# A change to a kernel

A Trainium2 kernel in raw Bass. Each change is traced through the code before it is run; then its result is given, and at the end why.

## The inputs

From the reference program:

~~~python
D_MODEL = 1024
BATCH = 1
SEQ = 512
DEPTH = 1
GRID_W = 64
N_Q_HEADS = 16
N_KV_HEADS = 4
HEAD_DIM = 64
ROPE_THETA = 10000.0
Q_BLOCK = 128
SSD_EXPAND = 2
D_INNER = SSD_EXPAND * D_MODEL
SSD_HEAD_DIM = 64
N_SSD_HEADS = D_INNER // SSD_HEAD_DIM
N_SSD_GROUPS = 4
D_STATE = 128
D_CONV = 5
CHUNK = 128
D_FF = 4 * D_MODEL
EPS = 1e-6
ATTN_Q_DIM = N_Q_HEADS * HEAD_DIM
ATTN_KV_DIM = N_KV_HEADS * HEAD_DIM
CONV_DIM = D_INNER + 2 * N_SSD_GROUPS * D_STATE
D_IN_PROJ = ATTN_Q_DIM + 2 * ATTN_KV_DIM + CONV_DIM + D_INNER + 2 * N_SSD_HEADS + 2 * D_MODEL
DEPTH_2 = 2
N_A = max(1, DEPTH_2 // 2)
N_B = DEPTH_2 - N_A
D_RNN = 1280
RNN_BLOCKS = 10
RNN_BW = D_RNN // RNN_BLOCKS
CONV_WIDTH = 4
LRU_C = 8.0
N_HEADS = 8
QK_NOPE = 128
QK_ROPE = 64
V_DIM = 128
KV_RANK = 256
Q_RANK = 384
ATTN_SCALE = (QK_NOPE + QK_ROPE) ** -0.5
_drawn_inputs = setup_inputs
def setup_inputs(seed=0):
    out = dict(first_inputs(seed))
    for name, value in second_inputs(seed + 1).items():
        if name != "x":
            out[name + "_2"] = value
    return out
def setup_inputs(seed=0):
    import zlib
    import numpy as np
    out = dict(_drawn_inputs(seed))
    spreads = {}
    factors = {'norm1_w': 8.0,
     'norm2_w': 5.822,
     'q_norm_w': 8.0,
     'k_norm_w': 8.0,
     'conv_b': 8.0,
     'ssd_D': 8.0,
     'ssd_norm_w': 8.0,
     'norm_a_2': 4.027,
     'b_rg_2': 8.0,
     'b_ig_2': 8.0,
     'norm_kv_2': 8.0,
     'kv_norm_2': 8.0,
     'norm_b_2': 8.0,
     'q_norm_2': 8.0,
     'final_norm_2': 2.839}
    for name, (base, spread) in spreads.items():
        noise = np.random.default_rng([zlib.crc32(name.encode()), seed]).standard_normal(out[name].shape)
        drawn = base * np.exp(spread * noise) if base else spread * noise
        out[name] = __import__('jax').numpy.asarray(drawn.astype(out[name].dtype))
    for name, factor in factors.items():
        out[name] = (out[name] * factor).astype(out[name].dtype)
    return out
~~~

## The kernel

This version passes the check below. Parts that the changes do not touch are left out, as marked.

~~~python
from contextlib import ExitStack
import concourse.bass as bass
from concourse import mybir
F32 = mybir.dt.float32
F32R = mybir.dt.float32r
BF16 = mybir.dt.bfloat16
ALU = mybir.AluOpType
ACT = mybir.ActivationFunctionType
AX = mybir.AxisListType.X
P = 128
D_MODEL, SEQ = 1024, 512
N_Q, N_KV, HD = 16, 4, 64
# ... lines 13 to 21 left out
NCH = SEQ // P
# ... lines 23 to 196 left out
        elif _k < POOLED.get(_name, 0):
            _p += _k > 0
            SQ_USED.append(("pool", max(_p, POOL_AT[_name] + 1)))
        else:
            _s += 1
            SQ_USED.append(("pe", _s))
    SUM_AT[_name] = _s
ADA_W = 2 * D_MODEL
ADA_G = 3
HALF_W = ADA_W // 2
ROW_GROUPS = 4
SUM_GROUPS = 4
ROW_W = HALF_W // ROW_GROUPS
PART_W = HALF_W // 4
PART_KT = PART_W // P
N_PARTS = 4
SWAP = [i ^ 16 for i in range(32)]
def slab_of(name):
    return TILES[name][1] // BPS
LAST_IN_BANK0 = [n for n in TILES if BANK_OF[n][0] == 0 and n in QK_AT or n == ("ga", N_EARLY - 2) and BANK_OF[n][0] == 0][-1]
LAST_TILE = {}
for _name in TILES:
    _, _at, _b = TILES[_name]
    for _s in range(_at // BPS, (_at + _b - 1) // BPS + 1):
        LAST_TILE[_s] = TILES[_name][0]
class Steps:
    def __init__(self, eng, sem):
        self.eng, self.sem, self.n = eng, sem, 0
    def __call__(self, ins):
        ins.then_inc(self.sem, 1)
        self.n += 1
    def settle(self, behind=0):
        self.eng.wait_ge(self.sem, self.n - behind)
def build(nc, d):
    with ExitStack() as ctx:
        stack = [ctx]
        def sb(name, shape, dt=F32):
            return stack[-1].enter_context(nc.sbuf_tensor(name, shape, dt))
        def sem(name):
            return ctx.enter_context(nc.semaphore(name))
        class Arena:
            def __enter__(self):
                stack.append(ExitStack())
                return self
            def __exit__(self, *e):
                stack.pop().close()
        raw = [sb(f"w_raw{b}", [P, SLAB]) for b in range(RAW_RING)]
        whi = [sb(f"w_hi{b}", [P, SLAB], F32R) for b in range(RING)]
        wlo = [sb(f"w_lo{b}", [P, SLAB], F32R) for b in range(RING)]
        xF = sb("x_stream", [P, KT, SEQ])
# ... lines 247 to 256 stand in the diff
        std, rstd, rs_ssd = sb("std", [P, SEQ]), sb("rstd", [P, SEQ]), sb("rstd_ssd", [P, SEQ])
        roots = sb("roots_by_token", [P, NCH * len(TOKEN_NORMS)])
        ident, trif, trib, ones, blk64 = (cst[:, i * P:(i + 1) * P] for i in range(5))
        identb, mask_kq, mask_qk = (cstb[:, i * P:(i + 1) * P] for i in range(3))
        def col(name, i=0, n=1):
            a = PCOL[name][0] + i
            return prm[:, a:a + n]
        modc, gain1, gain2 = small[:, 0:48], small[:, 48:56], small[:, 56:64]
        csl, cth, eps = small[:, 64:72], small[:, 72:80], small[:, 80:81]
# ... lines 266 to 272 stand in the diff
            with Arena():
                piece = [sb(f"ada_piece{b}", [P, 2, HALF_W]) for b in range(KT)]
            with Arena():
                csB = sb("cs_rows", [P, 4, SEQ])
                Ex = sb("C_decayed", [P, 4, SEQ])
                Dm = sb("M", [P, 4, SEQ])
                XS = [sb(n, [P, NCH, P]) for n in ("X_state_f", "X_state_b", "X_tok")]
                BF = [sb(f"B_feat{b}", [P, SEQ]) for b in range(2)]
                CF = [sb(f"C_feat{b}", [P, SEQ]) for b in range(2)]
                BT = sb("B_tok", [P, NCH, P])
                prev = sb("states", [P, 2, 3, P])
                xsF = [sb(f"x_feat{b}", [P, SEQ]) for b in range(2)]
                R2 = 2 * N_SSD
                dtT, csT, aT, wS, decB, dtw = (sb(n, [P, NCH, R2]) for n in ("dt", "cs", "a", "dt_decay", "chunk_decay",
                                                                              "dt_work"))
                dtx = sb("dt_work2", [P, NCH, R2])
                lnT, lnCs = dtx, sb("log_dt_minus_cs", [P, NCH, R2])
                dtF = Dm[:, 1, :]
                csF = Dm[0:R2, 0, :]
            with Arena():
                rope1 = sb("rope1_table", [P, 2, SEQ])
                kHL = [sb(f"k_hi_over_lo{g}", [P, SEQ], F32R) for g in range(N_KV)]
                kH = [sb(f"k_hi{g}", [HD + 1, SEQ], F32R) for g in range(N_KV)]
                qHH = [sb(f"q_hi_twice{b}", [P, SEQ], F32R) for b in range(Q_RING)]
                qL = [sb(f"q_lo{b}", [HD + 1, SEQ], F32R) for b in range(Q_RING)]
                vv = sb("v_and_ones", [P, NCH, N_KV, HD + 1])
                PT = sb("probs", [P, NCH, SEQ])
                inv_den = [sb(f"inverse_sum{b}", [P, NCH]) for b in range(2)]
                qF = sb("q_full", [P, QT, SEQ])
                std_last = sq_sum
            with Arena():
                cH, cL = sb("c_hi", [P, KT, SEQ], F32R), sb("c_lo", [P, KT, SEQ], F32R)
                piece2 = [sb(f"ada2_piece{b}", [P, ADA_W]) for b in range(2)]
                acc2 = [sb(f"ada2_acc{b}", [P, ADA_W]) for b in range(2)]
        with Arena():
            xacc = [sb(f"xb_conv{b}", [P, SEQ]) for b in range(XB)]
            xH = [sb(f"xb_hi{b}", [P, SEQ], F32R) for b in range(XB)]
            xL = [sb(f"xb_lo{b}", [P, SEQ], F32R) for b in range(XB)]
            t2 = sb("tanh_half_log_a", [P, RT, SEQ])
            xbi = sb("gated_x", [P, RT, SEQ])
            yH = [sb(f"y_hi{b}", [P, SEQ], F32R) for b in range(RT - KT)]
            yL = [sb(f"y_lo{b}", [P, SEQ], F32R) for b in range(RT - KT)]
            root_v = [sb(f"root{b}", [P, SEQ]) for b in range(2)]
            sil = [sb(f"gate_silu{b}", [P, SEQ]) for b in range(2)]
            yF = sb("y_full", [P, SEQ])
        with Arena():
# ... lines 319 to 332 left out
        bank = [ctx.enter_context(nc.psum_tensor(f"bank{i}", [P, SEQ], F32)) for i in range(8)]
        PST = CB = bank[2]
        XT, STF, STB, YP = bank[3:7]
        M, S, OP, DEN = bank[3:5], bank[5:7], bank[7], bank[4]
# ... lines 337 to 343 left out
        ROW, OQ, OT = bank[0], (bank[7], bank[1]), bank[2]
# ... lines 345 to 363 left out
        hiA, hiB, hiC, hiY, hiK, hiX = (sem(f"hi_{n}") for n in "ABCYKX")
        rdyA, rdyB, rdyC, rdyY, rdyK, rdyX = (sem(f"ready_{n}") for n in "ABCYKX")
        dt_turned = sem("dt_turned")
        sp_x, sp_e = sem("softplus_arg"), sem("softplus_exp")
        a_ready, cs_done, cs_ev, tot_e, cs_sb, cs_dram = (sem(n) for n in ("dt_a", "cs_psum", "cs_tok", "decay_arg",
                                                                           "cs_rows_sb", "cs_rows_dram"))
        wdec, decb = sem("decay_state"), sem("decay_chunk")
        dt_floor, ln_ready, lncs_ready, raw_exp, exp_masked, x_kept = (sem(n) for n in (
            "dt_floor", "log_dt", "log_dt_minus_cs", "exponents", "exponents_masked", "x_by_token"))
        csb_in, e_ready, ed_ready = sem("cs_in"), sem("C_decay"), sem("M_exp")
        conv_th, conv_done, z_th = sem("conv_tanh"), sem("conv_done"), sem("z_tanh")
        xt_done, xs_sc, bt_done, bt_ev, cb_done = (sem(n) for n in ("x_turned", "x_scaled", "B_turned", "B_tok",
                                                                           "CB_psum"))
        m_ready, ce_ready, st_done, rec_done = sem("M_ready"), sem("CE_ready"), sem("states_psum"), sem("states_run")
        y_done, yz_ready = sem("y_psum"), sem("y_gated")
        k_ready, q_ready, fills = sem("k_ready"), sem("q_ready"), sem("fills")
        swapped, rot_step, rope_done = sem("halves_swapped"), sem("rotation_product"), sem("roped")
        turned = sem("pair_turned")
        qk_done, exp_done, pv_done, o_ev = sem("scores"), sem("probs"), sem("pv"), sem("attn_out")
        mx_done, mx_red, rows_done, row_ready = sem("max_scores"), sem("max_taken"), sem("max_row"), sem("max_row_in_q")
        mrg = sem("merged")
        lam_e, lam_l = sem("lam_exp"), sem("lam_ln")
        c20, rg_th, ig_th, t2_done, xbi_done, s_done, xbs_done = (sem(n) for n in (
            "conv2_first", "rg_tanh", "ig_tanh", "tanh_half", "gated_x", "sqrt_done", "gated_x_scaled"))
        xb_scaled, gt_scaled = sem("xb_scaled"), sem("gt_scaled")
        p_ready, a_exp, am1_done, a_full = (sem(n) for n in ("decay_variance", "decay", "decay_minus_one", "decay_full"))
        g_th = sem("gate_tanh")
        ck_x = sem("c_normed")
        kr_ready, kn_hi, qr_ready, qn_hi, gh_th = (sem(n) for n in (
            "krope", "kn_hi", "qrope", "qn_hi", "gate2_tanh"))
        qk2, exp2, pv2, o2, mxd2, mxr2, rows2, row2, yb = (sem(n) for n in (
            "scores2", "probs2", "pv2", "attn2_out", "max2_scores", "max2_taken", "max2_row", "max2_row_in_q", "attn2_gated"))
        fin_ready = sem("final_ready")
        lat_scaled, gh_scaled = sem("latent_scaled"), sem("gate2_scaled")
        den_added, den_done = sem("probs_added"), sem("denominator")
        rope2_in = sem("rope2_in")
        def wait_tile(eng, name):
            eng.wait_ge(gemm_done, TILES[name][0] + 1)
        def wait_evac(eng, name):
            b, used = BANK_OF[name]
            eng.wait_ge(evac[b], used + 1)
        def gb(name):
            return bank[BANK_OF[name][0]]
        def inc_evac(ins, name):
            ins.then_inc(evac[BANK_OF[name][0]], 1)
        def by_token(norm):
            return roots[:, NCH * ROOT_AT[norm]:NCH * (ROOT_AT[norm] + 1)]
        def r32(ap):
            return ap.bitcast(F32)
        def token_half(half):
            return slice(half * SEQ // 2, (half + 1) * SEQ // 2)
        def roots_of_half(half):
            return by_token("fin")[:, half * NCH // 2:(half + 1) * NCH // 2]
        block = ctx.enter_context(nc.Block())
        @block.sync
        def _(sp):
            for n, dst in (("prm", prm), ("cst", cst), ("cstb", cstb)):
                sp.dma_start(dst[:, :], d[n]).then_inc(s_in, 16)
            for half in range(2):
                k = slice(half * KT // 2, (half + 1) * KT // 2)
                sp.dma_start(xF[:, k, :], d["x"][:, k, :]).then_inc(s_x[half], 16)
            for p in range(KT):
                sp.dma_start(piece[p][:, :, :], d["ada"][p].rearrange("p (k n) -> p k n", k=2)).then_inc(ada_in[p], 16)
                if p == KT // 2:
                    sp.dma_start(raw[0][:, :], d["ws"][0]).then_inc(w_in[0], 16)
            for s in range(1, RAW_RING):
                sp.dma_start(raw[s][:, :], d["ws"][s]).then_inc(w_in[s], 16)
            sp.dma_start(tbc[:, :], d["tb"].partition_broadcast(P)).then_inc(s_rates, 16)
            whole = (N_SLABS - RAW_RING + 1) // RAW_RING * RAW_RING
            with sp.Fori(RAW_RING, whole, RAW_RING) as s0:
                for b in range(RAW_RING):
                    sp.wait_ge(lo_done, s0 + (b - RAW_RING + 1))
                    sp.dma_start(raw[b][:, :], d["ws"][bass.ds(s0 + b, 1)].rearrange("o p n -> (o p) n"))\
                        .then_inc(w_in[b], 16)
            for s in range(whole, N_SLABS):
                sp.wait_ge(lo_done, s - RAW_RING + 1)
                sp.dma_start(raw[s % RAW_RING][:, :], d["ws"][s]).then_inc(w_in[s % RAW_RING], 16)
            out = d["out"].rearrange("k p n -> p k n")
            for half, step in ((0, 2), (1, 1)):
                w = token_half(half)
                for m in range(0, KT, step):
                    sp.wait_ge(fin_ready, half * KT + m + step)
                    sp.dma_start(out[:, m:m + step, w], xF[:, m:m + step, w]).then_inc(s_out, 16)
            sp.wait_ge(s_out, 16 * (KT + KT // 2))
        @block.gpsimd
        def _(pool):
            def fill_attention():
                parts = [(vv[:, :, :, HD:HD + 1], 1.0)]
                parts += [(r32(kH[g][HD:HD + 1, :]), 1.0) for g in range(N_KV)]
                for n, (part, value) in enumerate(parts):
                    nc.gpsimd.memset(part, value).then_inc(fills, 1)
                    pool.wait_ge(fills, n + 1)
            def add_square(norm, k):
                n, step = STAT_AT[norm][0] + k, POOL_AT[norm] + k - 1
                pool.wait_ge(sq_ready, n + 1)
# ... lines 459 to 508 left out
            def fold_low(n):
# ... lines 510 to 512 left out
                nc.gpsimd.tensor_tensor(halves[1][:, :, 1, :], halves[0][:, :, 1, :], r32(halves[1][:, :, 0, :]), ALU.subtract)\
                    .then_inc(lo_done, 1)
            def low(n, done):
                b = n % RING
                pool.wait_ge(hi_done, done)
                nc.gpsimd.tensor_tensor(wlo[b][:, :], raw[n % RAW_RING][:, :], r32(whi[b][:, :]), ALU.subtract)\
# ... lines 519 to 549 left out
        def _(act):
# ... lines 551 to 727 left out
            def max_row(h):
                act.wait_ge(rows_done, h + 1)
                A(qL[h % Q_RING][HD:HD + 1, :], ROW[0:1, :], ACT.Copy, scale=-1.0).then_inc(row_ready, 1)
# ... lines 731 to 804 left out
            for m in range(KT):
                hi_upto(slab_of(("wo", m)) + AHEAD)
                if m == KT - 1:
                    A(small[:, 81:82], eps, ACT.Sqrt)
# ... lines 809 to 863 left out
            def roots(first, count):
# ... lines 865 to 873 left out
                for n in range(first, first + count):
                    A(t2[:, n, :], t2[:, n, :], ACT.Identity, bias=ones[:, 0:1]).then_inc(a_full, 1)
# ... lines 876 to 959 left out
            def max_row2(h):
                act.wait_ge(rows2, h + 1)
                A(qrL[h % 2][QK_ROPE:QK_ROPE + 1, :], M[0][0:1, :], ACT.Copy, scale=-1.0).then_inc(row2, 1)
# ... lines 963 to 1000 left out
            A(small[:, 81:82], eps, ACT.Sqrt)
# ... lines 1002 to 1019 left out
        def _(pe):
# ... lines 1021 to 1086 left out
            def sum_squares(src, first, last):
                for c in range(NCH):
                    ins = mm(PST[:, c:c + 1], src[:, c * P:(c + 1) * P], ones[:, 0:1], start=(first and c == 0),
# ... lines 1090 to 1101 left out
            def qk_stat(name):
# ... lines 1103 to 1108 left out
                mm(PST[:, :], blk64, sq[n % 2][:, :], start=True, stop=True).then_inc(stat_mm, 1)
            def rows(norm):
                pe.wait_ge(rstd_ready, ROOT_AT[norm] + 1)
                r = by_token(norm)
                for c in range(NCH):
                    ins = nc.tensor.transpose(PST[:, c * P:(c + 1) * P], r[:, c:c + 1].broadcast_to([P, P]), ident)
# ... lines 1115 to 1118 left out
            def mod_sums(src, j):
# ... lines 1120 to 1122 left out
                for g in range(SUM_GROUPS):
                    r = slice(g * P // SUM_GROUPS, (g + 1) * P // SUM_GROUPS)
                    ins = mm(ADA[r, :], ones[:, r], src[:, g * SEQ:(g + 1) * SEQ], start=True, stop=True)
                ins.then_inc(mod_sum, 1)
            def turn_sums(j):
                pe.wait_ge(mod_kept, 1 + N_PARTS + j)
                for b in range(NCH):
                    ins = nc.tensor.transpose(ADA[:, b * P:(b + 1) * P], sums_row[:, b * P:(b + 1) * P], ident)
                ins.then_inc(ada_red, 1)
            def scale_piece(p):
                pe.wait_ge(ada_in[p], 16)
                for kk in range(2):
                    k = 2 * p + kk
                    for j in range(ROW_GROUPS):
                        r = slice(j * P // ROW_GROUPS, (j + 1) * P // ROW_GROUPS)
                        ins = mm(SCALE_ROWS[r, 0:ROW_W], csl[:, k:k + 1].broadcast_to([P, P // ROW_GROUPS]),
# ... lines 1139 to 1141 left out
            def shift_part(q):
# ... lines 1143 to 1147 left out
                for k in range(KT):
                    for j in range(PART_KT):
                        r = slice(j * P // PART_KT, (j + 1) * P // PART_KT)
                        ins = mm(SHIFT_ROWS[q % 2][r, 0:P], csl[:, k:k + 1].broadcast_to([P, P // PART_KT]),
                                 part[:, k, j * P:(j + 1) * P], start=(k == 0), stop=(k == KT - 1))
                ins.then_inc(mod_sum, 1)
            def turn_scale():
                pe.wait_ge(mod_kept, 1)
                for b in range(ROW_W // P):
                    ins = nc.tensor.transpose(SCALE_TURNED[:, b * P:(b + 1) * P], scale_rows[:, b * P:(b + 1) * P], ident)
                ins.then_inc(mod_turned, 1)
            def turn_shift(q):
# ... lines 1160 to 1162 left out
                nc.tensor.transpose(shift_turned[q], shift_rows[q], ident).then_inc(mod_turned, 1)
# ... lines 1164 to 1211 left out
            for dd, tri in ((0, trif), (1, trib)):
                r = slice(dd * N_SSD, (dd + 1) * N_SSD)
                mm(by_chunk[:, :, r], tri, aT[:, :, r], start=True, stop=True)
            for c in range(NCH):
                for dd, tri in ((0, trif), (1, trib)):
                    r = slice(dd * N_SSD, (dd + 1) * N_SSD)
                    mm(YP[r, c * P:(c + 1) * P], aT[:, c, r], tri, start=True, stop=True)
            ins = mm(STF[:, 0:NCH * R2], ones, aT[:, :, :].rearrange("p c r -> p (c r)"), start=True, stop=True)
# ... lines 1220 to 1230 left out
            for i in range(PAIRS):
# ... lines 1232 to 1236 left out
                for c in range(NCH):
                    ins = nc.tensor.transpose(XT[:, c * P:(c + 1) * P], xsF[i % 2][:, c * P:(c + 1) * P], ident)
                ins.then_inc(xt_done, 1)
                if pg == 0:
# ... lines 1241 to 1244 left out
                    for c in range(NCH):
                        ins = nc.tensor.transpose(STB[:, c * P:(c + 1) * P], BF[g % 2][:, c * P:(c + 1) * P], ident)
# ... lines 1247 to 1266 left out
                pe.wait_ge(x_kept, i + 1)
                pe.wait_ge(ce_ready, i + 1)
                pe.wait_ge(rec_done, i + 1)
                if i:
                    pe.wait_ge(yz_ready, i)
                halves = [slice(hh * HD, (hh + 1) * HD) for hh in range(2)]
                for c in range(NCH):
                    w = slice(c * P, (c + 1) * P)
                    for hh, hp in enumerate(halves):
                        mm(YP[hp, w], XS[2][:, c, hp], Dm[:, hh, w], start=True, stop=False)
                    if c:
                        for hh, hp in enumerate(halves):
                            ins = mm(YP[hp, w], prev[:, 0, c - 1, hp], Ex[:, hh, w], start=False, stop=(c == NCH - 1))
                    if c < NCH - 1:
                        for hh, hp in enumerate(halves):
                            ins = mm(YP[hp, w], prev[:, 1, c, hp], Ex[:, 2 + hh, w], start=False, stop=True)
                ins.then_inc(y_done, 1)
            pe.wait_ge(nfull, KT)
            for m in range(KT):
                mixer_tile(("so", N_GROUPS - 1, m), mid=(lambda: stat("ssd", PAIRS - 1)) if m == 0 else None)
            W2 = KVT * P
            def value_tiles():
                blk = list(weights(("v", 0)))
                for c in range(NCH):
                    start(("v", c))
                    for k in range(KT):
                        b, o = blk[KVT * k]
                        ins = split_mm(gb(("v", c))[:, 0:W2], aH[:, k, c * P:(c + 1) * P], aL[:, k, c * P:(c + 1) * P],
                                       whi[b][:, o:o + W2], wlo[b][:, o:o + W2], k == 0, k == KT - 1)
                    ins.then_inc(gemm_done, 1)
                    if c == 0:
                        qk_stat(QK[KVT])
            def scores_for_max(h, i):
                n = NCH * h + i
                if i == 0:
                    pe.wait_ge(q_ready, h + 1)
                    pe.wait_ge(k_ready, h // 4 + 1)
                if n >= 2:
                    pe.wait_ge(mx_red, n - 1)
                mm(M[i % 2][:, :], qHH[h % Q_RING][:, i * P:(i + 1) * P], kHL[h // 4][:, :], start=True,
                   stop=True).then_inc(mx_done, 1)
            def row_of_max(h):
                pe.wait_ge(mx_red, NCH * (h + 1))
# ... lines 1310 to 1316 stand in the diff
                if c == 0:
                    pe.wait_ge(row_ready, h + 1)
                    pe.wait_ge(fills, 1 + N_KV)
                n = NCH * h + c
                w = slice(c * P, (c + 1) * P)
                if n >= 2:
                    pe.wait_ge(exp_done, n - 1)
                mm(S[n % 2][:, :], kHL[g][:, w], qHH[b][:, :], start=True, stop=False)
                mm(S[n % 2][:, :], kH[g][:, w], qL[b][:, :], start=False, stop=True).then_inc(qk_done, 1)
            def values(h, c):
                pe.wait_ge(exp_done, NCH * h + c + 1)
                if c == 0 and h >= 2:
                    pe.wait_ge(o_ev, h - 1)
                W = HD + 1
                for i in range(NCH):
                    ins = mm(OQ[h % 2][:, i * W:(i + 1) * W], PT[:, c, i * P:(i + 1) * P], vv[:, c, h // 4, :],
                             start=(c == 0 and i == 0), stop=(c == NCH - 1 and i == NCH - 1))
                ins.then_inc(pv_done, 1)
            def turn_pair(u):
                pe.wait_ge(o_ev, 2 * (u + 1))
                if u:
                    pe.wait_ge(rdyB, PAIRS + u)
                for i in range(NCH):
                    ins = nc.tensor.transpose(OT[:, i * P:(i + 1) * P], t[4 + u % 2][:, i * P:(i + 1) * P], ident)
                ins.then_inc(turned, 1)
            def middle_of(n):
                if n and n != KVT + 1 and QK[n - 1] not in EARLY_IN_QK:
                    qk_stat(QK[n - 1])
                if n + 1 == len(QK):
                    wait_evac(pe, LAST_IN_BANK0)
                    row_of_max(0)
            for n, name in enumerate(QK):
                feature_tile(name, in_a, in_a_lo, mid=lambda: middle_of(n))
                if n == 0:
                    rows("ssd")
                if n == KVT:
                    value_tiles()
                if name in (("q", QT - 3), ("q", QT - 2)):
                    if name[1] == QT - 3:
                        pe.wait_ge(yz_ready, PAIRS)
                    for i in range(2):
                        scores_for_max(0, 2 * (name[1] - (QT - 3)) + i)
                if name == ("q", QT - 3):
# ... lines 1360 to 1457 left out
                    start(("vh", g, c))
                    w = slice(c * P, (c + 1) * P)
                    for k in range(CKT):
                        pe.wait_ge(rdyK, k + 1)
                        b, o = blk[VHEADS * k]
                        ins = split_mm(gb(("vh", g, c))[:, :], ckH[:, k, w], ckL[:, k, w],
                                       whi[b][:, o:o + w4], wlo[b][:, o:o + w4], k == 0, k == CKT - 1)
                    ins.then_inc(gemm_done, 1)
                    if (g, c) == (0, 1):
                        latent_squares(CQT)
            def key_tile(h):
                feature_tile(("kn", h), lambda k: ckH[:, k, :], lambda k: ckL[:, k, :])
            def query_rope_tile(u):
                feature_tile(("qr", u), lambda k: cqH[:, k, :], lambda k: cqL[:, k, :], (rdyK, CKT))
            def query_tile(h):
                feature_tile(("qn", h), lambda k: cqH[:, k, :], lambda k: cqL[:, k, :], (rdyK, CKT))
            def scores_for_max2(h, i):
                n = NCH * h + i
                b = h % 2
                if i == 0:
                    pe.wait_ge(kr_ready, 1)
                    pe.wait_ge(kn_hi, h + 1)
                    if h:
                        pe.wait_ge(qr_ready, h + 1)
                    else:
                        pe.wait_ge(tap_done, FIRST_ROPE + 3)
                    pe.wait_ge(qn_hi, h + 1)
                    if h:
                        pe.wait_ge(row2, h)
                if i == 1 and h >= 2:
                    pe.wait_ge(o2, h - 1)
                if n >= 2:
                    pe.wait_ge(mxr2, n - 1)
                w, keys = slice(i * P, (i + 1) * P), (i + 1) * P
                out = M[i % 2][:, 0:keys]
                mm(out, qnH[b][:, w], knH[b][:, 0:keys], start=True, stop=False)
                if i % 2:
                    before = slice((i - 1) * P, i * P)
                    mm(M[0][:, before], identb, mask_qk, start=False, stop=True).then_inc(mxd2, 1)
                    mm(M[1][:, w], identb, mask_qk, start=False, stop=False)
                ins = mm(out, qrHH[b][:, w], krHL[:, 0:keys], start=False, stop=(i % 2 == 1))
                if i % 2:
                    ins.then_inc(mxd2, 1)
# ... lines 1501 to 1507 stand in the diff
                pe.wait_ge(row2, h + 1)
                pe.wait_ge(qr_ready, h + 1)
                wait_evac(pe, ("kn", h))
                wait_evac(pe, ("qn", h))
                for c in range(NCH):
                    n = NCH * h + c
                    w, q = slice(c * P, (c + 1) * P), slice(c * P, SEQ)
                    if n >= 2:
                        pe.wait_ge(exp2, n - 1)
                    out = S[n % 2][:, q]
                    mm(out, knH[b][:, w], qnH[b][:, q], start=True, stop=False)
                    if c % 2:
                        before = slice((c - 1) * P, c * P)
                        mm(S[0][:, before], identb, mask_kq, start=False, stop=True).then_inc(qk2, 1)
                        mm(S[1][:, w], identb, mask_kq, start=False, stop=False)
                    mm(out, knH[b][:, w], qnL[b][:, q], start=False, stop=False)
                    mm(out, knL[b][:, w], qnH[b][:, q], start=False, stop=False)
                    mm(out, krHL[:, w], qrHH[b][:, q], start=False, stop=False)
                    ins = mm(out, krH[:, w], qrL[b][:, q], start=False, stop=(c % 2 == 1))
                    if c % 2:
                        ins.then_inc(qk2, 1)
            def values2(h, c):
                pe.wait_ge(exp2, NCH * h + c + 1)
                if c == 0 and h:
                    pe.wait_ge(o2, h)
                q = slice(c * P, SEQ)
                mm(OP[:, q], vm[:, c, h % VHEADS, :], PT2[:, c, q], start=(c == 0), stop=(c == NCH - 1)).then_inc(pv2, 1)
            def denominator(h):
                pe.wait_ge(den_added, (NCH - 1) * (h + 1))
                if h + 1 < N_HEADS:
                    pe.wait_ge(mxr2, NCH * (h + 2))
                mm(DEN[:, 0:P], ones, PT2[:, 0, 0:P], start=True, stop=True)
                mm(DEN[:, P:SEQ], ones, den_sum[:, P:SEQ], start=True, stop=True).then_inc(den_done, 1)
            values_tiles(0)
            key_tile(0)
            rows("cq")
            feature_tile(("gh", 0), in_b, in_b_lo)
            query_rope_tile(0)
            query_tile(0)
            def half_of_maxima(h, half):
                for i in (2 * half, 2 * half + 1):
                    scores_for_max2(h, i)
            feature_tile(("gh", 1), in_b, in_b_lo, mid=lambda: half_of_maxima(0, 0))
# ... lines 1551 to 1579 left out
                if (h + 1) % VHEADS == 0 and h + 1 < N_HEADS:
                    values_tiles((h + 1) // VHEADS)
            output_pair(2, KT)
            for m in range(2, KT - 2):
                feature_tile(("ob", m), in_a, in_a_lo)
            def half_tile(name, half, mid):
                w, blocks = token_half(half), TILES[name][2]
                for k, (b, o) in enumerate(weights(name)):
                    ins = split_mm(gb(name)[:, w], whi[b][:, o:o + P], wlo[b][:, o:o + P], in_a(k)[:, w], in_a_lo(k)[:, w],
                                   k == 0, k == blocks - 1)
                    if k == blocks // 2 - 1:
                        mid()
                ins.then_inc(gemm_done, 1)
            def half_sums(src, half, first, last):
                for c in range(NCH // 2):
                    t0 = half * SEQ // 2 + c * P
                    ins = mm(HALF_SUMS[half][:, c:c + 1], src[:, t0:t0 + P], ones[:, 0:1], start=(first and c == 0),
                             stop=(last and c == NCH // 2 - 1))
                return ins
            def half_stat(half, m):
                n0 = STAT_AT["fin"][0]
                if m == KT - 2:
                    pe.wait_ge(sq_added, POOL_AT["fin"] + KT - 3)
                    half_sums(sq_sum, half, True, False)
                pe.wait_ge(sq_ready, n0 + m + 1 + 2 * half)
                half_sums(sq[(n0 + m) % 2], half, False, m == KT - 1).then_inc(stat_mm, 1)
            def half_rows(half):
                pe.wait_ge(rstd_ready, ROOT_AT["fin"] + 1 + half)
                r = roots_of_half(half)
                for c in range(NCH // 2):
                    ins = nc.tensor.transpose(HALF_ROWS[half][:, c * P:(c + 1) * P], r[:, c:c + 1].broadcast_to([P, P]), ident)
                ins.then_inc(rows_ready, 1)
            for m in (KT - 2, KT - 1):
                start(("ob", m))
            half_tile(("ob", KT - 2), 0, lambda: None)
            half_tile(("ob", KT - 1), 0, lambda: half_stat(0, KT - 2))
            half_tile(("ob", KT - 2), 1, lambda: half_stat(0, KT - 1))
            half_rows(0)
            half_tile(("ob", KT - 1), 1, lambda: half_stat(1, KT - 2))
            half_stat(1, KT - 1)
            half_rows(1)
        @block.vector
        def _(ve):
# ... lines 1623 to 1632 stand in the diff
            ve.wait_ge(c_th, 1)
            v(V.tensor_scalar(csl, cth, 0.5, 0.5, ALU.mult, ALU.add))
            v.settle()
            V.tensor_tensor(csl, csl, col("c", 0, KT), ALU.mult).then_inc(c_ready, 1)
            ve.wait_ge(c_ready, 1)
            def ada_add(p, into):
                k = p % KT
                src = piece2[p % 2]
                ve.wait_ge(ada2_in[p % 2], 16 * ((p - KT) // 2 + 1))
                if k == 0:
                    V.tensor_scalar(into[:, :], src[:, :], csl[:, 0:1], None, ALU.mult).then_inc(ada_acc, 1)
                else:
                    ve.wait_ge(ada_acc, p - KT)
                    V.scalar_tensor_tensor(into[:, :], src[:, :], csl[:, k:k + 1], into[:, :], ALU.mult,
                                           ALU.add).then_inc(ada_acc, 1)
            def ada_finish(j):
                ve.wait_ge(ada_red, j)
                w = slice(2 * KT * j, 2 * KT * (j + 1))
                sums = ADA[:, :].rearrange("p (b g r) -> p g b r", b=NCH, g=SUM_GROUPS)[:, :, :, 0]
                V.tensor_tensor(modc[:, w].rearrange("p (g b) -> p g b", g=SUM_GROUPS), sums,
                                col("bada", 2 * KT * j, 2 * KT).rearrange("p (g b) -> p g b", g=SUM_GROUPS), ALU.add)\
                    .then_inc(mod_ready, 1)
                ve.wait_ge(mod_ready, j)
            def inverse(norm):
                ve.wait_ge(std_ready, ROOT_AT[norm] + 1)
                V.reciprocal(by_token(norm), by_token(norm)).then_inc(rstd_ready, 1)
            def wait_rows(norm):
                ve.wait_ge(rows_ready, ROOT_AT[norm] + 1)
            def norm_split(n0, gain, hi, lo, hi_sem, hi0, rdy, shift=None):
                def low(k):
                    ve.wait_ge(hi_sem, hi0 + k + 1)
                    if shift is None:
                        ins = V.tensor_tensor(lo[:, k, :], t[k % 2][:, :], r32(hi[:, k, :]), ALU.subtract)
                    else:
                        ins = V.scalar_tensor_tensor(lo[:, k, :], t[k % 2][:, :], shift(k), r32(hi[:, k, :]), ALU.add,
                                                     ALU.subtract)
                    ins.then_inc(rdy, 1)
                for k in range(KT):
                    if k >= 2:
                        low(k - 2)
                        ve.wait_ge(rdy, hi0 + k - 1)
                    V.scalar_tensor_tensor(t[k % 2][:, :], xF[:, k, :], gain(k), PST[:, :], ALU.mult, ALU.mult)\
                        .then_inc(nfull, 1)
# ... lines 1676 to 1678 left out
            def gain_low(norm, k, lo, hi, hi_sem, hi0, rdy):
                ve.wait_ge(hi_sem, hi0 + k + 1)
                V.scalar_tensor_tensor(lo[:, k, :], xF[:, k, :], col(norm, k), r32(hi[:, k, :]), ALU.mult, ALU.subtract)\
# ... lines 1682 to 1704 left out
            def low_a(k):
                ve.wait_ge(nfull, k + 1)
                ve.wait_ge(hiA, k + 1)
                V.scalar_tensor_tensor(aL[:, k, :], xF[:, k, :], modc[:, k:k + 1], r32(aH[:, k, :]), ALU.add, ALU.subtract)\
# ... lines 1709 to 1711 left out
            v.settle()
# ... lines 1713 to 1729 left out
            def log1p(e, z, z2, p, inv):
                v(V.tensor_scalar(inv, e, 2.0, None, ALU.add))
                v.settle()
                v(V.reciprocal(inv, inv))
                v.settle()
                v(V.scalar_tensor_tensor(z, e, 2.0, inv, ALU.mult, ALU.mult))
                v.settle()
                v(V.scalar_tensor_tensor(z2, z, 0.25, z, ALU.mult, ALU.mult))
                v.settle()
                v(V.tensor_scalar(p, z2, 1.0 / (2 * LOG_TERMS + 1), None, ALU.mult))
                v.settle()
                for k in range(LOG_TERMS - 1, 0, -1):
                    v(V.scalar_tensor_tensor(p, p, 1.0 / (2 * k + 1), z2, ALU.add, ALU.mult))
                    v.settle()
                v(V.scalar_tensor_tensor(p, p, 1.0, z, ALU.add, ALU.mult))
                v.settle()
            def conv_taps(name):
# ... lines 1747 to 1750 left out
                else:
# ... lines 1752 to 1754 left out
                    v.settle()
                for n, j in enumerate((0, 1, 3, 4)):
# ... lines 1757 to 1761 left out
                    if n < 3:
                        v(ins)
                        v.settle()
# ... lines 1765 to 1779 left out
            bias = tbc[:, None, 0:R2].broadcast_to([P, NCH, R2])
# ... lines 1781 to 1787 left out
            for c in halves:
                v.settle(0 if c.start else 1)
                V.scalar_tensor_tensor(dtw[:, c, :], x_arg[:, c, :], -1.0, dtT[:, c, :], ALU.mult, ALU.min).then_inc(sp_x, 1)
            def log1p_by_halves(e, z, z_kept, z2, p, inv):
                def both(op, ready=lambda half: v.settle(1)):
# ... lines 1793 to 1805 left out
            for c in halves:
                v.settle(1)
                v(V.scalar_tensor_tensor(x_arg[:, c, :], x_arg[:, c, :], 0.0, wS[:, c, :], ALU.max, ALU.add))
            ve.wait_ge(sp_e, 3)
            for c in halves:
                v.settle(0 if c.start else 1)
                V.scalar_tensor_tensor(aT[:, c, :], x_arg[:, c, :], -1.0, tbc[:, None, R2:2 * R2].broadcast_to([P, NCH // 2, R2]),
# ... lines 1813 to 1820 left out
            v.settle()
# ... lines 1822 to 1830 left out
            v.settle()
# ... lines 1832 to 1840 left out
            def gated_low(i):
                ve.wait_ge(hiB, i + 1)
                ve.wait_ge(yz_ready, i + 1)
                V.scalar_tensor_tensor(bL[:, i % KT, :], t_yz[i % 2], w05[:, i:i + 1], r32(bH[:, i % KT, :]), ALU.mult,
                                       ALU.subtract).then_inc(rdyB, 1)
            for i in range(PAIRS):
# ... lines 1847 to 1851 left out
                for n, (buf, tab, dd) in enumerate(((XS[0], wS, 0), (XS[1], wS, 1))):
                    h0 = dd * N_SSD + 2 * i
                    ins = V.tensor_tensor(buf[:, :, :].rearrange("p c (h d) -> p c h d", h=2), xt,
                                          tab[:, :, h0:h0 + 2, None].broadcast_to([P, NCH, 2, HD]), ALU.mult)
# ... lines 1856 to 1859 left out
                V.tensor_tensor(Ex[:, :, :], Ex[:, :, :], CF[g % 2][:, None, :].broadcast_to([P, 4, SEQ]), ALU.mult)\
# ... lines 1861 to 1867 left out
                for n in (1, 2):
                    v.settle()
# ... lines 1870 to 1889 left out
                V.tensor_tensor(Dm[:, 0:2, :], Dm[:, 0:2, :], CB[:, None, :].broadcast_to([P, 2, SEQ]), ALU.mult)\
# ... lines 1891 to 1909 left out
                v.settle()
# ... lines 1911 to 1918 left out
            def rotated(name):
                ve.wait_ge(rot_step, 2 * (QK_AT[name] + 1))
                v(V.tensor_tensor(t[3][:, :], t[3][:, :], t[2][:, :], ALU.add))
                v.settle()
# ... lines 1923 to 1930 left out
            def turn_k(j):
# ... lines 1932 to 1934 left out
                for hh in range(2):
# ... lines 1936 to 1940 left out
                    else:
                        v(ins)
                        v.settle()
                    v(V.tensor_copy(kHL[g][0:HD, :], t[2][0:HD, :]))
                    v(V.tensor_copy(kH[g][0:HD, :], t[2][0:HD, :]))
                    v.settle()
                    V.tensor_tensor(kHL[g][HD:P, :], t[2][0:HD, :], r32(kHL[g][0:HD, :]), ALU.subtract).then_inc(k_ready, 1)
# ... lines 1948 to 1952 left out
            def split_q(h):
# ... lines 1954 to 1959 left out
                v.settle()
                V.tensor_tensor(qL[b][0:HD, :], qF[own, u, :], r32(qHH[b][own, :]), ALU.subtract).then_inc(q_ready, 1)
            def share(h):
# ... lines 1963 to 1970 left out
                v.settle()
                V.tensor_tensor(out, o[:, :, 0:HD], inv[:, :, None].broadcast_to([P, NCH, HD]), ALU.mult).then_inc(o_ev, 1)
            def split_pair(u):
                ve.wait_ge(hiB, PAIRS + u + 1)
                V.tensor_tensor(bL[:, u, :], OT[:, :], r32(bH[:, u, :]), ALU.subtract).then_inc(rdyB, 1)
            def max_of(h, i):
# ... lines 1977 to 1979 left out
                V.tensor_reduce(mx[h % 2][:, i:i + 1], M[i % 2][:, :], AX, ALU.max).then_inc(mx_red, 1)
# ... lines 1981 to 2016 left out
            for m in range(KT):
# ... lines 2018 to 2020 left out
                v.settle()
# ... lines 2022 to 2031 left out
                v.settle()
# ... lines 2033 to 2035 left out
                V.scalar_tensor_tensor(cL[:, m, :], out[:, :], 0.5, r32(cH[:, m, :]), ALU.mult, ALU.subtract)\
# ... lines 2037 to 2050 left out
            v.settle()
# ... lines 2052 to 2055 left out
            def recurrence_rates():
# ... lines 2057 to 2060 left out
                v.settle()
                v(V.tensor_scalar(nsp2, e, 4.0, None, ALU.mult))
                V.tensor_scalar(nsp, e, 2.0, None, ALU.mult).then_inc(lam_e, 1)
            for f in range(FQ):
                if f == 1:
                    recurrence_rates()
                for m in range(KT):
# ... lines 2068 to 2071 left out
                    v.settle()
                    ve.wait_ge(hiB, 24 + n + 1)
                    V.tensor_tensor(bL[:, m, :], full[:, :], r32(bH[:, m, :]), ALU.subtract).then_inc(rdyB, 1)
# ... lines 2075 to 2098 left out
            def conv_taps2(n):
                name, out = ("xb", n), xacc[n % XB]
                ve.wait_ge(c20, n + 1)
                for j in range(3):
# ... lines 2103 to 2105 left out
                    if j < 2:
                        v(ins)
                        v.settle()
                    else:
                        inc_evac(ins, name)
            def conv_low(n):
# ... lines 2112 to 2115 left out
                V.tensor_tensor(xL[n % XB][:, :], xacc[n % XB][:, :], r32(xH[n % XB][:, :]), ALU.subtract).then_inc(rdyX, 1)
# ... lines 2117 to 2128 left out
            def gate_y(n):
# ... lines 2130 to 2132 left out
                v.settle()
                inc_evac(V.tensor_tensor(yF[:, :], gb(name)[:, :], xbi[:, n, :], ALU.mult), name)
            def y_low(n):
# ... lines 2136 to 2142 left out
                V.scalar_tensor_tensor(lo, yF[:, :], 0.5, r32(hi), ALU.mult, ALU.subtract).then_inc(rdy, 1)
# ... lines 2144 to 2195 left out
            v(V.memset(r32(krH[QK_ROPE:QK_ROPE + 1, :]), 1.0))
            def compress(norm, gain, n0, tiles, lo):
                def low(i):
                    ve.wait_ge(hiK, n0 + i + 1)
                    hi = (ckH if lo is ckL else cqH)[:, i, :]
                    V.tensor_tensor(lo[:, i, :], t[i % 2][:, :], r32(hi), ALU.subtract).then_inc(rdyK, 1)
# ... lines 2202 to 2212 left out
            def turn_halves(rows):
                v.settle()
                v(V.stream_shuffle(turned_q[rows, :], t[1][rows, :], SWAP))
                v.settle()
# ... lines 2217 to 2222 left out
            def rope_key():
                ve.wait_ge(rope2_in, 32)
                ve.wait_ge(rdyK, CKT)
                v.settle()
# ... lines 2227 to 2229 left out
                v.settle()
                v(V.tensor_copy(krHL[0:R, :], t[0][0:R, :]))
                v(V.tensor_copy(krH[0:R, :], t[0][0:R, :]))
                v.settle()
                V.tensor_tensor(krHL[R:P, :], t[0][0:R, :], r32(krHL[0:R, :]), ALU.subtract).then_inc(kr_ready, 1)
                ve.wait_ge(kr_ready, 1)
            def rope_queries(u):
# ... lines 2237 to 2242 left out
                if u:
                    v(ins)
                    v.settle()
# ... lines 2246 to 2257 left out
            def key_low(h):
                b = h % 2
                ve.wait_ge(kn_hi, h + 1)
                inc_evac(V.tensor_tensor(knL[b][:, :], gb(("kn", h))[:, :], r32(knH[b][:, :]), ALU.subtract), ("kn", h))
            def query_low(h):
                b = h % 2
                ve.wait_ge(qn_hi, h + 1)
                inc_evac(V.tensor_tensor(qnL[b][:, :], gb(("qn", h))[:, :], r32(qnH[b][:, :]), ALU.subtract), ("qn", h))
            def query_rope(h):
# ... lines 2267 to 2273 left out
                v.settle()
                V.tensor_tensor(qrL[b][0:R, :], t[0][own, :], r32(qrHH[b][own, :]), ALU.subtract).then_inc(qr_ready, 1)
            def first_query_rope_low():
                ve.wait_ge(tap_done, FIRST_ROPE + 3)
                V.tensor_tensor(qrL[0][0:R, :], t[0][0:R, :], r32(qrHH[0][0:R, :]), ALU.subtract).then_inc(qr_ready, 1)
            def max2_of(h, which=range(NCH)):
                for i in which:
# ... lines 2281 to 2283 left out
                    V.tensor_reduce(mx[h % 2][:, i:i + 1], M[i % 2][:, 0:(i + 1) * P], AX, ALU.max).then_inc(mxr2, 1)
# ... lines 2285 to 2288 left out
            def split_head(h):
                ve.wait_ge(hiA, 4 * KT + h + 1)
                V.scalar_tensor_tensor(aL[:, h, :], t[2][:, :], 0.5, r32(aH[:, h, :]), ALU.mult, ALU.subtract)\
# ... lines 2292 to 2303 left out
            for h in range(N_HEADS):
# ... lines 2305 to 2321 left out
                v.settle()
# ... lines 2323 to 2353 left out
def kernel(x, c, w_ada, b_ada, norm1_w, norm2_w, w_in, q_norm_w, k_norm_w, conv_w, conv_b, A_log, dt_bias, ssd_D,
# ... lines 2355 to 2418 left out
    cst = np.concatenate([r == s, r <= s, r >= s, np.ones((P, P)), blk], axis=1).astype(f32)
# ... lines 2420 to 2438 left out
    inputs = {
        "prm": prm, "cst": cst, "cstb": cstb, "ws": stream, "rope1": rope1, "rope2": rope2,
# ... lines 2441 to 2452 left out
~~~

## The check

Each version is built for the chip and then run in the instruction-level simulator with its race detector on. The run must end, and the outputs must be finite and agree with the reference within bounds. A version can fail by a data race, a semaphore race, a deadlock, NaN or inf, wrong values, a read of memory that it has not written, or a refusal by the build. The simulator fills memory that was never written with NaN and refuses most reads of bytes that still belong to an earlier tile.

## Change 1, to the kernel above

~~~diff
--- before.py
+++ after.py
@@ -247,10 +247,12 @@
         aH, aL = sb("a_hi", [P, KT, SEQ], F32R), sb("a_lo", [P, KT, SEQ], F32R)
         bH, bL = sb("b_hi", [P, KT, SEQ], F32R), sb("b_lo", [P, KT, SEQ], F32R)
         prm = sb("params", [P, N_PRM])
-        cst = sb("consts", [P, 5 * P])
+        with Arena():
+            cst = sb("consts", [P, 5 * P])
+        ident_r, cst_rest = sb("identity_rounded", [P, P], F32R), sb("consts_behind", [P, 4 * P])
         cstb = sb("consts_bf16", [P, 3 * P], BF16)
         tbc = sb("dt_bias_and_A_log", [P, 4 * N_SSD])
-        small = sb("small", [P, 320])
+        small = sb("small", [P, 312])
         t = [sb(f"tmp{i}", [P, SEQ]) for i in range(6)]
         sq = [sb(f"sq{i}", [P, SEQ]) for i in range(2)]
         sq_sum = sb("square_sum", [P, SEQ])
@@ -266,7 +268,8 @@
         w05, cwh, hbr = small[:, 82:98], small[:, 98:242], small[:, 242:262]
         nsp, lt = small[:, 262:272], small[:, 272:312]
         nsp2 = lt[:, 0:RT]
-        mx = [small[:, 312:316], small[:, 316:320]]
+        maxima = sb("maxima", [P, 2 * NCH], F32R)
+        mx = [maxima[:, 0:NCH], maxima[:, NCH:2 * NCH]]
         with Arena():
             ga_early = sb("gates_early", [P, N_EARLY, SEQ])
             fold = ga_early[:, N_EARLY - 1, 0:FOLDED]
@@ -1310,7 +1313,7 @@
                 if h:
                     pe.wait_ge(row_ready, h)
                 for i in range(NCH):
-                    ins = nc.tensor.transpose(ROW[:, i * P:(i + 1) * P], mx[h % 2][:, i:i + 1].broadcast_to([P, P]), ident)
+                    ins = mm(ROW[0:1, i * P:(i + 1) * P], mx[h % 2][:, i:i + 1], ident_r[:, :], start=True, stop=True)
                 ins.then_inc(rows_done, 1)
             def scores(h, c):
                 g, b = h // 4, h % Q_RING
@@ -1501,7 +1504,7 @@
             def row_of_max2(h):
                 pe.wait_ge(mxr2, NCH * (h + 1))
                 for i in range(NCH):
-                    ins = nc.tensor.transpose(M[0][:, i * P:(i + 1) * P], mx[h % 2][:, i:i + 1].broadcast_to([P, P]), ident)
+                    ins = mm(M[0][0:1, i * P:(i + 1) * P], mx[h % 2][:, i:i + 1], ident_r[:, :], start=True, stop=True)
                 ins.then_inc(rows2, 1)
             def scores2(h):
                 b = h % 2
@@ -1623,10 +1626,12 @@
             v = Steps(ve, v_step)
             V = nc.vector
             ve.wait_ge(s_in, 48)
+            v(V.tensor_copy(ident_r[:, :], ident))
             v(V.memset(eps, EPS))
             v(V.tensor_scalar(cwh, prm[:, PCOL["cw"][0]:PCOL["cw"][0] + 6 * 24], 0.5, None, ALU.mult))
             v(V.tensor_scalar(w05, col("ssdn", 0, PAIRS), 0.5, None, ALU.mult))
             V.tensor_scalar(hbr, prm[:, PCOL["brg"][0]:PCOL["brg"][0] + 2 * RT], 0.5, None, ALU.mult).then_inc(vec_prep, 1)
+            v.settle()
             V.tensor_tensor(fold, ident[:, 0:FOLDED], ident[:, FOLDED:P], ALU.add).then_inc(vec_prep, 1)
             V.scalar_tensor_tensor(lt[:, 0:RT], col("lam", 0, RT), -1.0, col("lam", 0, RT), ALU.mult, ALU.min)\
                 .then_inc(lam_e, 1)
~~~

### Trace

1. The hunks in order.
 - Buffers: `cst` (5·128 fp32, 2560 bytes per partition) moves into an `Arena` that closes at once. `ident_r` (F32R, 512 bytes) and `cst_rest` (2048 bytes) follow. `small` goes from 320 to 312 columns.
 - `mx`: two 4-column views of a new F32R tensor `maxima` (8 columns), in place of `small[:, 312:320]`.
 - `row_of_max`: four transposes into `ROW` (bank 0) become four matmuls into `ROW[0:1, ...]`, with stationary `mx` column i and moving `ident_r`.
 - `row_of_max2`: the same into `M[0]` (bank 3).
 - Vector: a counted `tensor_copy(ident_r, ident)` after `s_in` 48, and a `v.settle()` before the `fold` add.

2. Placement. Closing the arena frees the 2560 bytes of `cst`, and the next two tensors need 512 + 2048 = 2560 bytes. `ident_r` therefore lies on `cst[:, 0:128]`, which is `ident`, and `cst_rest` lies on `trif`, `trib`, `ones` and `blk64`. Nothing printed writes `cst_rest`, so it only keeps those bytes reserved. Everything behind starts where it did. `small` loses 32 bytes and `maxima` adds 32, so total space is unchanged.

3. Does anything still index `small` past 312? The printed views are 0:48, 48:56, 56:64, 64:72, 72:80, 80:81, column 81, 82:98, 98:242, 242:262, 262:272 and 272:312. The last one, `lt`, ends exactly at 312. `nsp2` is inside `lt`. No view runs over.

4. Who writes `ident_r` before its first read? The sync queue loads `cst`, and `ve.wait_ge(s_in, 48)` requires the full count of all three DMAs (3 × 16), so the data has landed. The copy then reads fp32 1.0 and 0.0 and writes the same values as F32R at the same addresses. The source and destination coincide exactly, element for element. The Trainium skill's VectorE page warns about partially overlapping operands in the two-port modes; here each port reads and writes its own half at identical addresses, and the stored bits do not change for 0 and 1.

5. Is the next Vector read of those bytes safe? The `fold` add reads `ident[:, 0:FOLDED]` and `ident[:, FOLDED:P]`. A same-engine read after write is not ordered by the pipeline flush. The counted steps before it are the copy, `memset(eps)`, `cwh` and `w05`, so `v.n` is 4. The added `v.settle()` waits for `v_step` ≥ 4, which only all four completions can give. The `hbr` instruction between increments `vec_prep`, not `v_step`. The added settle closes this hazard.

6. Can TensorE read `ident` while the copy rewrites it? A printed use is `turn_scale`, which waits for `mod_kept` 1. The sums kept there come from `scale_piece`, whose stationary operand is `csl`. `csl` is produced by Vector: `v.settle()`, then the product that increments `c_ready`. That settle already covers the copy, so anything that depends on a finished `csl` follows the copy. The wait in front of `scale_piece` is not printed, but its stationary operand comes only from that product. Later transposes follow on the same queue or wait for later values. Lines 1164 to 1211, where the TensorE stream begins, are left out; whether something there touches `ident` earlier is not visible.

7. Other engines on those bytes: the printed ScalarE use of the constants is `bias=ones[:, 0:1]`, columns 384 on, outside the first 128. `fold` readers can use `vec_prep`, whose second increment comes from the add itself and hence follows the copy. The copy does not touch `trif`, `trib`, `ones` or `blk64`.

8. Extra `v_step` increment: `Steps` raises `n` with each counted instruction, and `settle` computes its target from `n`. One more step shifts both sides alike, including `settle(1)`. No printed line waits on `v_step` with a fixed number.

9. What does the new matmul compute? `mm(out, lhsT, rhs)` gives `lhsT.T @ rhs`, as in `mm(PST[:, c:c+1], src block, ones[:, 0:1])`. The stationary operand is [128, 1] and the moving one [128, 128], so the output is [1, 128], matching `ROW[0:1, i*P:(i+1)*P]`. Element j is the sum over k of mx[k]·I[k, j], which is mx[j]. For i = 0, 1 and 3 the columns are 0:128, 128:256 and 384:512, all in one 2 KiB bank. Both inputs are F32R, as in `mm(M[i % 2], qHH, kHL)`. A single-column F32R stationary operand occurs nowhere else in the printed code, and the Trainium skill does not say it is barred. The output is fp32 in PSUM, starting at partition 0.

10. PSUM bits: each of the four has `start=True`, which clears the bits of bank × quadrant 0 and overwrites its own columns. None accumulates, so clearing the neighbour's bits loses nothing; data is kept. Partitions 1 to 127 are no longer written. Do readers need them? `max_row` reads `ROW[0:1, :]` and `max_row2` reads `M[0][0:1, :]`, one partition each. For the next head, `scores_for_max2(h+1, 0)` waits for `row2` h+1 and begins with `start=True`, so bits set on quadrant 0 do no harm.

11. Order around the row: `row_of_max(h)` keeps `mx_red` ≥ 4(h+1) and `row_ready` ≥ h. For h = 0 it waits for 4; for h = 1 for 8 and 1; for h = 15 for 64 and 15. The increment `rows_done` sits on the last of four matmuls, which complete in program order. `row_of_max2` keeps `mxr2` ≥ 4(h+1), up to 32 for h = 7. The writes to `mx[h % 2]` have the same slots and signals as before; the guards against reuse in lines 1977 to 1979 and 2281 to 2283 are left out and not altered.

12. Values: `tensor_reduce` now rounds the maximum to F32R. Formerly the exact maximum was carried and then rounded when `ACT.Copy` with scale -1.0 wrote `qL[HD]` or `qrL[QK_ROPE]`; `qL` is F32R. Rounding first and negating gives the same number. The softmax shift also cancels between numerator and denominator. Could 0·mx make NaN? Every query row has at least its own diagonal key unmasked, so the maxima are finite.

13. Legality of the reduce: the output is SBUF, 4 bytes wide, with one PSUM input. The operation is max, not a sum, so it accumulates no rounding error. No printed line shows a check that refuses an F32R result there, and other Vector instructions already write F32R, such as `kHL`.

14. Weighing: no certain fault appears. The riskiest new access is the in-place write of `ident`, closed against the `fold` read by the new `v.settle()`, and against TensorE by the settle in front of `c_ready`. What remains open is a build rule on the one-column F32R operand or on the F32R reduce, and an unseen early use of `ident`. The forecast is that the version passes.

Verdict before the run: it passes the check (chance of passing: 79 in 100).

### Result

The version read memory that it had not written, or went out of bounds.

~~~text
RuntimeError: Attempt to read data for sbuf tensor consts (id: 30) accessed memory that's potentially conflicting with
  - identity_rounded (line 234, 
~~~

## Trying a fix

The message says that a read through `consts` met bytes that belong to `identity_rounded`; it is cut inside "line 234", so neither the reading instruction nor the rest of the list shows. The new `Arena` puts `ident_r` on the 512 bytes of `cst[:, 0:128]`. The DMA fills them as `consts`, and `V.tensor_copy(ident_r[:, :], ident)` then writes them as `identity_rounded`. `ident` is still a view of `cst`, so the `fold` add after the new `v.settle()`, likely the refused read, and every later `transpose(..., ident)` reads through the old owner. Equal values and order do not help. A repair must read the rewritten bytes through their new owner. Redefining `ident` as an F32 view of `ident_r` mends all those places at once; only the copy keeps reading `cst`.

~~~diff
--- before.py
+++ after.py
@@ -259,5 +259,6 @@
         std, rstd, rs_ssd = sb("std", [P, SEQ]), sb("rstd", [P, SEQ]), sb("rstd_ssd", [P, SEQ])
         roots = sb("roots_by_token", [P, NCH * len(TOKEN_NORMS)])
-        ident, trif, trib, ones, blk64 = (cst[:, i * P:(i + 1) * P] for i in range(5))
+        ident = ident_r[:, :].bitcast(F32)
+        trif, trib, ones, blk64 = (cst[:, i * P:(i + 1) * P] for i in range(1, 5))
         identb, mask_kq, mask_qk = (cstb[:, i * P:(i + 1) * P] for i in range(3))
         def col(name, i=0, n=1):
@@ -1627,5 +1628,5 @@
             V = nc.vector
             ve.wait_ge(s_in, 48)
-            v(V.tensor_copy(ident_r[:, :], ident))
+            v(V.tensor_copy(ident_r[:, :], cst[:, 0:P]))
             v(V.memset(eps, EPS))
             v(V.tensor_scalar(cwh, prm[:, PCOL["cw"][0]:PCOL["cw"][0] + 6 * 24], 0.5, None, ALU.mult))
~~~

After the copy, no printed line reads the first 128 columns through `cst`, and `consts_behind` is never written, so the other four constants should keep their owner. Space and semaphore counts do not move. An unseen use of `ident` before the copy would now read unwritten bytes, though the settle covers the printed uses. A build rule on the one-column F32R operand, or a tracker coarser than bytes, could still refuse it. A pass is more likely than not. Chance of passing: 73 in 100.

The patched version passed the check.

The run confirms that naming `ident_r` is enough for this check; it was not run on a chip, and does not show which read was refused. Addresses, values and order stay, so the patch only quiets the check. It gives nothing up. "only the copy keeps reading `cst`" is false: `trif`, `trib`, `ones` and `blk64` remain views of it. "is never written" holds for printed lines alone. "A repair must read the rewritten bytes through their new owner" is too strict: an `ident_r` on bytes of its own, if the space allows, would leave the reads of `cst` as they were. An early use of `ident` between the DMA and the copy would meet written bytes of `consts`, not "unwritten bytes".

## Why change 1 failed

The rule is read from the message: most reads are refused when their bytes have passed to another tensor than the one they name. Here they pass at that tensor's first write, not at its allocation: the patched version still reads `cst[:, 0:P]` in the copy, after `ident_r` is allocated.

By the printed code only the checker objects (not run on a chip): the copy puts 1.0 and 0.0 back where they stood, and the settle orders the `fold` read. In the kernel before the change, `cst` had bytes of its own and no second name.

The trace in hindsight. Step 5 asked whether the next Vector read of those bytes is safe, and answered for order alone. It took up the `fold` add over `ident[:, 0:FOLDED]`, asked only whether it was ordered after the copy, and closed with "The added settle closes this hazard." That holds for order, but the same settle fixes the add behind the write that changes the owner.

Step 2 had already found that `ident_r` lies on `ident`, and step 4 named the copy as the writer. What was assumed is that equal bytes at an equal address suffice. The line `ident, trif, trib, ones, blk64 = (cst[:, i * P:(i + 1) * P] for i in range(5))`, unchanged by the diff, showed that every later read through `ident` uses the old name. Apart from the cause, step 2's "Everything behind starts where it did" is too wide: by the sizes in the diff, the tensors from `t` to `roots` start 32 bytes earlier, because `small` shrinks ahead of them and `maxima` comes after them.

Steps 6 and 7 again treated the transposes and other engines as a matter of order and of columns only. Step 14 called the overlap closed and left the wrong risks open: the one-column F32R operand and the F32R reduce are both kept in the patched version, which passes.

To carry over. When a new tensor is laid on the bytes of one still in use, list every read of those bytes after its first write and check which tensor's name each uses; in this checker, order and identical values do not make a read under the old name legal.
